# A change to a kernel

A Trainium2 kernel in raw Bass. Each change is traced through the code before it is run; then its result is given, and at the end why.

## The inputs

From the reference program:

~~~python
D_MODEL = 2048
BATCH = 1
SEQ = 512
DEPTH = 1
D_MIX = D_MODEL
SSM_WIDTH = D_MIX // 2
SSM_GROUP = 16
SSM_GROUPS = SSM_WIDTH // SSM_GROUP
SSM_STATE = 64
SSM_CHUNK = 128
DIFF_WIDTH = D_MIX // 4
DIFF_HEADS = 4
DIFF_HEAD_DIM = DIFF_WIDTH // (2 * DIFF_HEADS)
DIFF_V_DIM = 2 * DIFF_HEAD_DIM
XATTN_WIDTH = D_MIX - SSM_WIDTH - DIFF_WIDTH
XATTN_HEADS = 4
XATTN_HEAD_DIM = XATTN_WIDTH // XATTN_HEADS
MEM_TOKENS = 256
ROPE_THETA = 10000.0
Q_BLOCK = 128
NORM_EPS = 1e-6
MASK_VALUE = -1e30
_first_inputs = first_inputs
_narrow_inputs = first_inputs
DEPTH_2 = 2
CTX_LEN = 256
GRID_W = 64
D_MIX_2 = D_MODEL
HEAD_DIM = 128
ATTN_W = D_MIX_2 // 2
N_HEADS = ATTN_W // HEAD_DIM
N_KV_HEADS = 2
GQA_GROUP = N_HEADS // N_KV_HEADS
KV_W = N_KV_HEADS * HEAD_DIM
POOL_W = D_MIX_2 // 4
POOL_WINDOWS = (2, 4, 8, 16)
POOL_GROUPS = len(POOL_WINDOWS)
POOL_GC = POOL_W // POOL_GROUPS
FOURIER_W = D_MIX_2 - ATTN_W - POOL_W
FOURIER_GROUPS = 4
OFF_Q = 0
OFF_K = OFF_Q + ATTN_W
def setup_inputs(seed=0):
    out = dict(first_inputs(seed))
    for name, value in second_inputs(seed + 1).items():
        if name != "x":
            out[name + "_2"] = value
    return out
def setup_inputs(seed=0):
    import zlib
    import numpy as np
    out = dict(_drawn_inputs(seed))
    spreads = {}
    factors = {'b_glu': 4.925,
     'c_2': 8.0,
     'ctx_2': 8.0,
     'c_ctx_2': 8.0,
     'ada_w_2': 8.0,
     'ada_b_2': 53.067,
     'norm_g_2': 8.0,
     'w_in_2': 8.0,
     'q_norm_g_2': 64.0,
     'k_norm_g_2': 64.0,
     'pool_w_2': 8.0,
     'pool_scale_2': 8.0,
     'fourier_w_2': 8.0,
     'w_out_2': 8.0,
     'final_norm_g_2': 7.946}
    for name, (base, spread) in spreads.items():
        noise = np.random.default_rng([zlib.crc32(name.encode()), seed]).standard_normal(out[name].shape)
        drawn = base * np.exp(spread * noise) if base else spread * noise
        out[name] = __import__('jax').numpy.asarray(drawn.astype(out[name].dtype))
    for name, factor in factors.items():
        out[name] = (out[name] * factor).astype(out[name].dtype)
    return out
~~~

## The kernel

This version passes the check below. Parts that the changes do not touch are left out, as marked.

~~~python
import math
from contextlib import ExitStack
import numpy as np
import concourse.bass as bass
from concourse import mybir
F32 = mybir.dt.float32
F32R = mybir.dt.float32r
I32 = mybir.dt.int32
ALU = mybir.AluOpType
ACT = mybir.ActivationFunctionType
AX = mybir.AxisListType
P = 128
D = 2048
KC = D // P
T = 512
CT = 256
W = T + CT
TB = T // P
IN1 = 5120 // P
IN2 = 4608 // P
# ... lines 21 to 26 left out
LAYERS = 2
HEADS2, KV2 = 8, 2
# ... lines 29 to 39 left out
        self.h, self.base = handle, CREDIT
    def at(self, n):
        return self.base + n
class Steps:
    def __init__(self, eng, count):
        self.eng, self.count = eng, count
        self.n = count.base
        self.steps = 0
        self.sem, self.now = count.h, self.n
    def step(self):
        self.n = self.n + 1
        self.steps += 1
        self.sem, self.now = self.count.h, self.n
        return self.sem
    def tell(self, count, n):
        self.sem, self.now = count.h, count.at(n)
        return self.sem
# ... lines 57 to 69 left out
        self.sem, self.now = self.count.h, self.n
    def end(self):
        self.count.base = self.n
def first(i):
    return isinstance(i, int) and i == 0
def row(ap, n):
    if isinstance(n, int):
        return ap[n]
    return ap[bass.ds(n, 1)].rearrange("a p n -> (a p) n")
def program(nc, cp, const, rope2, cn_sn, cs, invcnt, pos, x_in, mem_in, ctx_in, w_in, w_mem, w_glu,
            w_out, w_in2, w_out2, ada_w, ssm_b, ssm_c, pool_w, four_w, out):
    ctx = ExitStack()
    with ctx:
        def sb(name, shape, dt=F32):
            return ctx.enter_context(nc.sbuf_tensor(name, shape, dt))
        counts = []
        def count(name):
            counts.append(Count(ctx.enter_context(nc.semaphore(name))))
            return counts[-1]
        def dram(name, shape):
            return nc.dram_tensor(name, shape, F32, kind="Internal").ap()
        h_hi = sb("h_hi", [P, KC, W], F32R)
        h_lo = sb("h_lo", [P, KC, W], F32R)
        w_hi = sb("w_hi", [P, 2, D], F32R)
        w_lo = sb("w_lo", [P, 2, D], F32R)
        raw = sb("raw", [P, 4, D])
        xw = sb("xw", [P, KC * W])
        ident = sb("ident_sb", [P, P])
# ... lines 98 to 101 left out
        wide = sb("wide", [P, 3 * W])
# ... lines 103 to 106 left out
        stat = sb("stat", [P, 32])
# ... lines 108 to 110 left out
        psum = [ctx.enter_context(nc.psum_tensor(f"ps{i}", [P, 1024], F32)) for i in range(4)]
        def bank(i):
            return psum[i // 2][:, (i % 2) * 512:(i % 2 + 1) * 512]
# ... lines 114 to 116 left out
        proj2 = dram("proj2", [IN2, P, W])
        resid = dram("resid", [KC, P, W])
        mixd = dram("mixd", [8, P, W])
# ... lines 120 to 124 left out
        loaded = [count(f"loaded{i}") for i in range(8)]
        stored = [count(f"stored{i}") for i in range(4)]
# ... lines 127 to 131 left out
        staged = count("staged")
        va, vp, vv = count("steps_act"), count("steps_pool"), count("steps_vec")
# ... lines 134 to 141 left out
        s_ready, neg_max, exp_done, p_ready, t_ready, t_out, o_ready, o_read = (
# ... lines 143 to 145 left out
        (rope_in, mix_in, sq_done, sums_done, root_done, qn_done, rot_done, rot_read, q_done, up_in, uf_in, cnt_in,
         pgate_in, fgate_in, pool_st, four_st, chan_done, y_copied, four_done, pooled, pool_done, p_tanh, f_tanh,
         pool_out, four_out, resid_in, resid_out, mixd_in, mixd_hi, mixd_lo) = (count(n) for n in (
             "rope_in", "mix_in", "sq_done", "sums_done", "root_done", "qn_done", "rot_done", "rot_read", "q_done",
             "up_in", "uf_in", "cnt_in", "pgate_in", "fgate_in", "pool_st", "four_st", "chan_done", "y_copied",
             "four_done", "pooled", "pool_done", "p_tanh", "f_tanh", "pool_out", "four_out", "resid_in", "resid_out",
# ... lines 152 to 157 stand in the diff
        tanh_g, silu_done = count("tanh_g"), count("silu_done")
        sq_added, s_act, s_vec, ssm_out, e_done, cz_done = (count(n) for n in (
            "sq_added", "s_act", "s_vec", "ssm_out", "e_done", "cz_done"))
        turn_in, turn_out = count("turn_in"), count("turn_out")
        half_used, half_hi, half_lo, quarter_lo = (count(n) for n in ("half_used", "half_hi", "half_lo", "quarter_lo"))
        row_sums, sums_read, inverted = count("row_sums"), count("sums_read"), count("inverted")
        m1, m2, m3, m4, m5, m6 = (count(f"stage{i}") for i in range(1, 7))
        def linear(iters, wslot, nk, h0, segs, per_slot=1, store=None, act_out=None, vec_out=None,
# ... lines 166 to 172 left out
            def accs(par):
                return [bank(2 * par + q)[:, 0:b - a] for q, (a, b) in enumerate(segs)]
            def stage(par):
# ... lines 176 to 284 left out
                    def _(pool):
                        side.gpsimd(pool)
# ... lines 287 to 325 left out
        def prime(sp, wslot):
            for n in range(4):
                sp.dma_start(raw[:, n, :], wslot(n)).then_inc(raw_full[n].h, 16)
# ... lines 329 to 699 left out
            def take(size):
                at[0] += size
                return xw[:, at[0] - size:at[0]]
# ... lines 703 to 1029 left out
            def end(self):
                for c in range(8):
                    loaded[c].base += 48
                for m in (m1, m2, m3, m4, m5, m6, tanh_g, silu_done):
                    m.base += 8
        def glu():
# ... lines 1036 to 1155 left out
            m3.base += 8
            m4.base += 16
            m5.base += 2
            mix_in.base += 48
# ... lines 1160 to 1184 stand in the diff
            mx, nm, sm, rs = ([stat[:, 4 * q + z:4 * q + z + 1] for q in range(2)] for z in range(4))
            scale = float(P) ** -0.5
            nkv = heads // group
            cuts = [(0, T)] + ([(T, W)] if qcols > T else [])
            with nc.Block() as block:
                @block.sync
                def _(sp):
                    for i in range(heads):
# ... lines 1193 to 1214 stand in the diff
                def _(pe):
                    def values(kv):
                        pe.wait_ge(loaded[4].h, loaded[4].at(16 * (kv + 1)))
                        pe.wait_ge(sums_read.h, sums_read.at(kv * group))
                        for c in range(nch):
                            ins = pe.transpose(t_ps[:, c * P:(c + 1) * P], v_t[:, c * P:(c + 1) * P], ident[:])
                        ins.then_inc(m3.h, 1)
                    def scores(g):
                        i, u_ = divmod(g, nu)
                        kv = i // group
                        q0, k0, nk = units[u_]
# ... lines 1226 to 1237 left out
                    for i in range(heads):
                        kv = i // group
# ... lines 1240 to 1266 left out
                def _(pool):
                    for g in range(total):
                        u_ = g % nu
                        pool.wait_ge(inverted.h, inverted.at(g + 1))
                        pool.wait_ge(row_sums.h, row_sums.at(g // nu))
                        q0 = units[u_][0]
                        pool.tensor_tensor(diag[:, q0:q0 + P], ident[:], rs[g % 2].to_broadcast([P, P]), ALU.mult).then_inc(p_ready.h, 1)
                @block.scalar
                def _(act):
                    def v_out(kv):
                        act.wait_ge(m3.h, m3.at(kv + 1))
                        act.wait_ge(o_ready.h, o_ready.at(kv * group))
                        act.activation(v_sb.rearrange("p c d -> p (c d)"), t_ps[:, 0:nkeys], ACT.Copy).then_inc(m4.h, 1)
                    def exp(g):
                        nk = units[g % nu][2]
                        act.wait_ge(neg_max.h, neg_max.at(g + 1))
                        act.wait_ge(t_ready.h, t_ready.at(g - 1))
                        act.wait_ge(inverted.h, inverted.at(g - 1))
                        act.activation(p_sb[g % 2][:, 0:nk], s_ps[g % 2][:, 0:nk], ACT.Exp, bias=nm[g % 2],
                                       scale=scale, accum_out=sm[g % 2]).then_inc(exp_done.h, 1)
# ... lines 1287 to 1289 left out
                    for i in range(heads):
                        for u_ in range(nu):
                            g = nu * i + u_
                            if g + 2 < total:
# ... lines 1294 to 1306 stand in the diff
                        act.activation(h_hi[:, chunk0 + i, 0:qcols], res, ACT.Copy).then_inc(m6.h, 1)
                @block.vector
                def _(dve):
                    st = Steps(dve, vv)
                    def peak(g):
                        nk = units[g % nu][2]
                        dve.wait_ge(s_ready.h, s_ready.at(g + 1))
                        dve.tensor_reduce(mx[g % 2], s_ps[g % 2][:, 0:nk], AX.X, ALU.max).then_inc(st.step(), 1)
                        dve.wait_ge(st.sem, st.now)
                        dve.tensor_scalar(nm[g % 2], mx[g % 2], -scale, None, ALU.mult).then_inc(st.tell(neg_max, g + 1), 1)
                    def low(i):
                        dve.wait_ge(m6.h, m6.at(i + 1))
                        dve.tensor_tensor(h_lo[:, chunk0 + i, 0:qcols], res, h_hi[:, chunk0 + i, 0:qcols].bitcast(F32),
                                          ALU.subtract).then_inc(st.step(), 1)
                        dve.wait_ge(st.sem, st.now)
                    peak(0)
                    peak(1)
                    for i in range(heads):
                        for u_ in range(nu):
                            g = nu * i + u_
                            q0, k0, nk = units[u_]
                            dve.wait_ge(exp_done.h, exp_done.at(g + 1))
                            dve.wait_ge(p_ready.h, p_ready.at(g - 1))
                            dve.reciprocal(rs[g % 2], sm[g % 2]).then_inc(inverted.h, 1)
                            dve.wait_ge(t_ready.h, t_ready.at(g + 1))
                            if u_ == 0:
                                dve.wait_ge(o_ready.h, o_ready.at(i))
                            dve.tensor_copy(pt[:, k0 // P:(k0 + nk) // P, q0:q0 + P],
                                            t_ps[:, 0:nk].rearrange("p (c q) -> p c q", q=P)).then_inc(t_out.h, 1)
                            if g + 2 < total:
                                peak(g + 2)
                        dve.wait_ge(m1.h, m1.at(i + 1))
                        dve.scalar_tensor_tensor(th, th, 1.0, g_sb, ALU.add, ALU.mult).then_inc(st.tell(m2, i + 1), 1)
# ... lines 1340 to 1349 stand in the diff
                        dve.wait_ge(o_ready.h, o_ready.at(i + 1))
                        dve.scalar_tensor_tensor(res, o_ps[:, 0:qcols], 0.5, th, ALU.mult, ALU.mult).then_inc(m5.h, 1)
                    low(heads - 1)
                    st.end()
# ... lines 1354 to 1358 left out
            loaded[5].base += 16 * heads
            for s in (s_ready, neg_max, exp_done, inverted, p_ready, t_ready, t_out):
                s.base += total
            for s in (o_ready, row_sums, sums_read, m1, m2, m5, m6):
# ... lines 1363 to 1372 stand in the diff
            o_sb = [raw1[:, (3 + h) * T:(4 + h) * T] for h in range(4)]
            at = [0]
            def take(size):
                at[0] += size
                return xw[:, at[0] - size:at[0]]
            q_sb, k_sb, v_t, qr, kr, rq, rk, r2 = (take(T) for _ in range(8))
            v_sb = take(T).rearrange("p (c d) -> p c d", d=P)
            p_sb = [[take(T) for _ in range(2)] for _ in range(2)]
            w_sb = [take(T) for _ in range(2)]
            wt = take(TB * T).rearrange("p (c q) -> p c q", c=TB)
            g_sb, th, sq, rt, res = (take(T) for _ in range(5))
            s_ps = [[bank(0), bank(1)], [bank(2), bank(3)]]
            t_ps, o_ps, r_ps, v_ps = bank(4), bank(5), bank(6), bank(7)
            scale = 64.0 ** -0.5
# ... lines 1387 to 1406 left out
                    def scores(i, b):
                        pe.wait_ge(exp_done.h, exp_done.at(2 * (4 * i + b) - 2))
                        for c in range(2):
                            ins = pe.matmul(s_ps[b % 2][c][:, 0:(b + 1) * P], qr[64 * c:64 * c + 64, b * P:(b + 1) * P],
                                            kr[64 * c:64 * c + 64, 0:(b + 1) * P], start=True, stop=True)
                        ins.then_inc(s_ready.h, 1)
# ... lines 1413 to 1458 left out
                    def turned(i, b):
                        act.wait_ge(t_ready.h, t_ready.at(4 * i + b + 1))
                        if b == 0:
                            act.wait_ge(o_ready.h, o_ready.at(i))
                        act.activation(wt[:, 0:b + 1, b * P:(b + 1) * P],
                                       t_ps[:, 0:(b + 1) * P].rearrange("p (c q) -> p c q", q=P), ACT.Copy).then_inc(t_out.h, 1)
# ... lines 1465 to 1471 left out
                    def v_out(i):
                        act.wait_ge(m3.h, m3.at(i + 1))
                        act.wait_ge(o_ready.h, o_ready.at(i))
                        act.activation(v_sb.rearrange("p c d -> p (c d)"), v_ps, ACT.Copy).then_inc(m4.h, 1)
# ... lines 1476 to 1481 left out
                    def high(i):
                        act.wait_ge(m5.h, m5.at(i + 1))
                        act.activation(h_hi[:, 8 + i, 0:T], res, ACT.Copy).then_inc(m6.h, 1)
# ... lines 1485 to 1511 left out
                    def low(i):
                        pool.wait_ge(m6.h, m6.at(i + 1))
                        pool.tensor_tensor(h_lo[:, 8 + i, 0:T], res, h_hi[:, 8 + i, 0:T].bitcast(F32), ALU.subtract).then_inc(mixd_lo.h, 1)
# ... lines 1515 to 1642 left out
            def end(self):
                for c in (ctx_sq, ctx_added, ctx_scaled, ctx_hi, ctx_low):
                    c.base += KC
                ctx_sum.base += 1
                ctx_root.base += 1
        def out_projection(weights, base, segs, gate_layer, then=None, side=None):
# ... lines 1649 to 1704 left out
        def projections(l):
# ... lines 1706 to 1729 left out
            stage = [xw[:, q * W:(q + 1) * W] for q in range(2)]
            q_next, k_next, v_next = (xw[:, q * W:(q + 1) * W] for q in (13, 14, 15))
            at = [2 * W]
            def take(size):
                at[0] += size
                return xw[:, at[0] - size:at[0]]
# ... lines 1736 to 1739 left out
            q_sb = [take(W) for _ in range(4)]
            sq, root, turned = take(W), take(W), take(T)
# ... lines 1742 to 1745 left out
            sums = [take(pad) for _ in range(2)]
            y_sum, y = take(8 * P), take(12 * P)
# ... lines 1748 to 1753 stand in the diff
            pool_ps, f_lat, f_ctx = psum[2], bank(7), bank(6)[:, 0:CT]
            nch = width // P
            f_scale = [0.5 / math.sqrt(T * P), 0.5 / math.sqrt(CT * P)]
            def accs(n, segs):
                return [bank(2 * n + q)[:, 0:b - a] for q, (a, b) in enumerate(segs)]
# ... lines 1759 to 1764 left out
            with nc.Block() as block:
                @block.sync
                def _(sp):
# ... lines 1768 to 1783 left out
                    for iters, n0, segs, kind in parts:
# ... lines 1785 to 1831 left out
                        def mix_turn(c):
# ... lines 1833 to 1857 left out
                            else:
# ... lines 1859 to 1864 left out
                                sp.dma_start(f_gate[:, 0:width], proj2[24 + g][:, 0:width]).then_inc(fgate_in.h, 16)
                        turns(st, iters, body, kind)
                        before = segs
                    for n in (34, 35):
                        sp.wait_ge(staged.h, staged.at(n + 1))
                        sp.dma_start(proj2[n][:, 0:width], stage[n % 2][:, 0:width]).then_inc(stored[n % 2].h, 16)
                    sp.wait_ge(pool_st.h, pool_st.at(64))
                    sp.wait_ge(four_st.h, four_st.at(64))
                @block.scalar
                def _(act):
                    st = Steps(act, va)
# ... lines 1876 to 1884 stand in the diff
                    act.activation(rms, bank(4), ACT.Sqrt, bias=lam[:, 7:8], scale=1.0 / D).then_inc(rms_ready.h, 1)
                    if l:
                        act.wait_ge(sum_ready.h, sum_ready.at(2))
                        act.activation(rms_c, sums_c, ACT.Sqrt, bias=lam[:, 7:8], scale=1.0 / D).then_inc(rms_ready.h, 1)
                    else:
# ... lines 1890 to 1894 left out
                        act.activation(rms, sum_ps, ACT.Sqrt, bias=lam[:, 7:8], scale=1.0 / D).then_inc(rms_ready.h, 1)
# ... lines 1896 to 1961 left out
                def _(dve):
# ... lines 1963 to 1973 left out
                    def low(k):
                        if not low_on_pool(k):
                            dve.wait_ge(hi_ready.h, hi_ready.at(k + 1))
                            dve.scalar_tensor_tensor(h_lo[:, k, 0:T], xk[:, k, 0:T], shift_at(k), h_hi[:, k, 0:T].bitcast(F32),
                                                     ALU.add, ALU.subtract).then_inc(low_ready_v.h, 1)
# ... lines 1979 to 1995 left out
                    dve.tensor_tensor(w_lo[:, 1, :], raw[:, 3, :], w_hi[:, 1, :].bitcast(F32), ALU.subtract).then_inc(lo_done.h, 1)
                    if l:
# ... lines 1998 to 2003 stand in the diff
                                n = n0 + 4 * i + j
                                dve.wait_ge(hi_done.h, hi_done.at(n + 1))
                                dve.tensor_tensor(w_lo[:, j % 2, :], raw[:, j, :], w_hi[:, j % 2, :].bitcast(F32),
                                                  ALU.subtract).then_inc(lo_done.h, 1)
                                if kind == "ctx":
                                    for k in range(4 * j, 4 * j + 4):
# ... lines 2010 to 2015 stand in the diff
                                    mix_turn(4 * i + j - 2)
                        def qk_turn(i, j, s):
# ... lines 2018 to 2056 left out
                        def mix_turn(c):
# ... lines 2058 to 2097 left out
                            else:
# ... lines 2099 to 2104 left out
                                dve.scalar_tensor_tensor(pt_, pool_ps[:, 0:width], col("pool_scale", 4 * l + g), pt_,
                                                         ALU.mult, ALU.mult).then_inc(st.tell(pool_out, g + 1), 1)
                                dve.wait_ge(f_tanh.h, f_tanh.at(g + 1))
                                dve.scalar_tensor_tensor(ft_, ft_, 1.0, f_gate[:, 0:width], ALU.add, ALU.mult).then_inc(st.step(), 1)
# ... lines 2109 to 2112 left out
                                    dve.scalar_tensor_tensor(th_, f_ctx.rearrange("p (z a) -> p a z", z=2), f_scale[1], th_,
                                                             ALU.mult, ALU.mult).then_inc(st.step(), 1)
                                th_ = f_th[:, 0:T].rearrange("p (a r) -> p a r", r=4)
# ... lines 2116 to 2121 stand in the diff
                def _(pool):
                    pool.wait_ge(hi_done.h, hi_done.at(2))
                    pool.tensor_tensor(w_lo[:, 1, :], raw[:, 1, :], w_hi[:, 1, :].bitcast(F32), ALU.subtract).then_inc(lo_done.h, 1)
# ... lines 2125 to 2276 left out
            for q in range(2):
                stored[q].base += 16 * IN2 // 2
            for q in range(4):
                q_in[q].base += 48
# ... lines 2281 to 2287 stand in the diff
            with nc.Block() as block:
                @block.tensor
                def _(pe):
                    pe.matmul(bank(0), ones[:], acc_sq[:, 0:T], start=True, stop=False)
                    pe.matmul(bank(0), ones[:], tmp[:, 0:T], start=False, stop=True).then_inc(m3.h, 1)
                @block.scalar
                def _(act):
                    act.wait_ge(m3.h, m3.at(1))
                    act.activation(tmp[:, 0:T], bank(0), ACT.Sqrt, bias=lam[:, 7:8], scale=1.0 / D).then_inc(m4.h, 1)
# ... lines 2297 to 2307 left out
                def _(sp):
                    for q in range(4):
                        sp.wait_ge(m1.h, m1.at(4 * q + 4))
                        sp.dma_start(out[:, 4 * q:4 * q + 4, :], xk[:, 4 * q:4 * q + 4, 0:T]).then_inc(m2.h, 16)
                    sp.wait_ge(m2.h, m2.at(64))
# ... lines 2313 to 2315 left out
        linear(2, lambda n: row(w_mem, n), KC, 0, [(T, W)], store=lambda n: row(mkv, n), primed=True, side=prep,
               then=lambda n: w_glu[n])
# ... lines 2318 to 2324 left out
        def first_layer(j):
            return row(w_in2, j) if j < 2 else x_in[:, 4 * (j - 2):4 * (j - 1), :].rearrange("p k n -> p (k n)")
        out_projection(w_out, 0, [(0, T)], None, then=first_layer, side=ctx_side)
        ctx_side.end()
        both = [(0, T), (T, W)]
# ... lines 2330 to 2346 stand in the diff
    return np.asarray(a, np.float32).reshape(n, P).T
def _blocks(w):
# ... lines 2349 to 2353 left out
def _constants():
    f = np.float32
    ident = np.eye(P, dtype=f)
# ... lines 2357 to 2396 left out
    parts = {
        "norm_pre": _cols(v["norm_pre"][0], 16), "norm_post": _cols(v["norm_post"][0], 16),
        "norm_mem": _cols(v["norm_mem"][0], 16),
        "norm_g": np.concatenate([_cols(v["norm_g_2"][l], 16) for l in range(2)], 1),
        "final": _cols(v["final_norm_g_2"], 16),
        "qk_gain": np.concatenate([np.concatenate([np.repeat(v["q_norm_g_2"][l][:, None], 8, 1),
# ... lines 2403 to 2453 left out
~~~

## The check

Each version is built for the chip and then run in the instruction-level simulator with its race detector on. The run must end, and the outputs must be finite and agree with the reference within bounds. A version can fail by a data race, a semaphore race, a deadlock, NaN or inf, wrong values, a read of memory that it has not written, or a refusal by the build. The simulator fills memory that was never written with NaN and refuses most reads of bytes that still belong to an earlier tile.

## Change 1, to the kernel above

~~~diff
--- before.py
+++ after.py
@@ -152,6 +152,8 @@
              "mixd_in", "mixd_hi", "mixd_lo"))
         low_ready, low_ready_v = count("low_ready"), count("low_ready_v")
         odd_copied, shifted = count("odd_copied"), count("shifted")
+        t_ready_b, t_out_b, pt_hi_a, pt_hi_b, v_high, v_split, res_done, res_hi, res_lo, gate_tanh = (count(n) for n in (
+            "t_ready_b", "t_out_b", "pt_hi_a", "pt_hi_b", "v_high", "v_split", "res_done", "res_hi", "res_lo", "gate_tanh"))
         row_out = [count(f"row_out{i}") for i in range(4)]
         ctx_sq, ctx_added, ctx_sum, ctx_root, ctx_scaled, ctx_hi, ctx_low = (count(n) for n in (
             "ctx_sq", "ctx_added", "ctx_sum", "ctx_root", "ctx_scaled", "ctx_hi", "ctx_low"))
@@ -1160,25 +1162,20 @@
             chan_done.base += 2
             y_copied.base += 2
             four_st.base += 32
-        def attention(heads, group, units, nkeys, qcols, q_src, k_src, v_src, g_src, chunk0, then, mixed=False):
+        def attention(heads, group, units, nkeys, qcols, q_src, k_src, v_src, g_src, chunk0, then):
             nch = nkeys // P
             at = [0]
             def take(size):
                 at[0] += size
                 return xw[:, at[0] - size:at[0]]
-            th, res, g_sb = take(W if mixed else qcols)[:, 0:qcols], take(W if mixed else qcols)[:, 0:qcols], take(qcols)
-            if mixed:
-                q_sb, k_sb, v_t = ([xw[:, q * W:q * W + n]] for q, n in ((13, qcols), (14, nkeys), (15, nkeys)))
-                v_t = v_t[0]
-            else:
-                q_sb, k_sb, v_t = [take(qcols)], [take(nkeys)], take(nkeys)
+            th, res, g_sb = take(qcols), take(qcols), take(qcols)
+            q_sb, k_sb, v_t = [take(qcols)], [take(nkeys)], take(nkeys)
             q_sb += [wide[:, 0:qcols]]
             k_sb += [wide[:, W:W + nkeys]]
             diag = wide[:, 2 * W:2 * W + qcols]
             v_sb = take(nkeys).rearrange("p (c d) -> p c d", d=P)
             p_sb = [take(nkeys) for _ in range(2)]
             pt = take(nch * qcols).rearrange("p (c q) -> p c q", c=nch)
-            mix_sb = take(qcols) if mixed else None
             s_ps, t_ps, o_ps = [psum[0], psum[1]], psum[2], psum[3]
             nu = len(units)
             total = nu * heads
@@ -1193,22 +1190,15 @@
                         kv = i // group
                         if i > 1:
                             sp.wait_ge(s_ready.h, s_ready.at(nu * (i - 1)))
-                        if i or not mixed:
-                            sp.dma_start(q_sb[i % 2], q_src(i)).then_inc(loaded[i % 2].h, 16)
-                        if i % group == 0 and (i or not mixed):
+                        sp.dma_start(q_sb[i % 2], q_src(i)).then_inc(loaded[i % 2].h, 16)
+                        if i % group == 0:
                             if kv > 1:
                                 sp.wait_ge(s_ready.h, s_ready.at(nu * group * (kv - 1)))
                             sp.dma_start(k_sb[kv % 2], k_src(kv)).then_inc(loaded[2 + kv % 2].h, 16)
                             sp.wait_ge(m3.h, m3.at(kv))
                             sp.dma_start(v_t, v_src(kv)).then_inc(loaded[4].h, 16)
-                        if mixed and i == 1:
-                            for q in range(2):
-                                sp.wait_ge(stored[q].h, stored[q].at(0))
                         sp.wait_ge(m2.h, m2.at(i))
                         sp.dma_start(g_sb, g_src(i)).then_inc(loaded[5].h, 16)
-                        if mixed:
-                            sp.wait_ge(mixd_lo.h, mixd_lo.at(i))
-                            sp.dma_start(mix_sb, mixd[i][:, 0:qcols]).then_inc(mixd_in.h, 16)
                         if i == 0:
                             prime(sp, then)
                 @block.tensor
@@ -1294,13 +1284,7 @@
                                 exp(g + 2)
                         act.wait_ge(loaded[5].h, loaded[5].at(16 * (i + 1)))
                         act.wait_ge(m5.h, m5.at(i))
-                        if mixed and i == 0:
-                            for q in range(2):
-                                act.wait_ge(stored[q].h, stored[q].at(0))
                         act.activation(th, g_sb, ACT.Tanh, scale=0.5).then_inc(m1.h, 1)
-                        if mixed:
-                            act.wait_ge(mixd_in.h, mixd_in.at(16 * (i + 1)))
-                            act.activation(h_hi[:, 8 + i, 0:qcols], mix_sb, ACT.Copy).then_inc(mixd_hi.h, 1)
                         if (i + 1) % group == 0 and i + 1 < heads:
                             v_out(i // group + 1)
                         act.wait_ge(m5.h, m5.at(i + 1))
@@ -1340,10 +1324,6 @@
                         dve.wait_ge(st.sem, st.now)
                         dve.wait_ge(row_sums.h, row_sums.at(i + 1))
                         dve.tensor_tensor(th, th, t_ps[:, 0:qcols], ALU.mult).then_inc(st.tell(sums_read, i + 1), 1)
-                        if mixed:
-                            dve.wait_ge(mixd_hi.h, mixd_hi.at(i + 1))
-                            dve.tensor_tensor(h_lo[:, 8 + i, 0:qcols], mix_sb, h_hi[:, 8 + i, 0:qcols].bitcast(F32),
-                                              ALU.subtract).then_inc(mixd_lo.h, 1)
                         if i:
                             low(i - 1)
                         dve.wait_ge(st.sem, st.now)
@@ -1363,10 +1343,245 @@
                 s.base += heads
             m3.base += nkv
             m4.base += nkv
-            if mixed:
-                mixd_in.base += 16 * heads
-                mixd_hi.base += heads
-                mixd_lo.base += heads
+        def layer_attention(l, then):
+            width = T if l == LAYERS - 1 else W
+            group = HEADS2 // KV2
+            latent = [(b * P, 0, W) for b in range(TB)]
+            units = latent if width == T else latent[0:2] + [(T, T, CT), (T + P, T, CT)] + latent[2:4]
+            nu = len(units)
+            pairs = nu // 2
+            total = nu * HEADS2
+            scale = float(P) ** -0.5
+            def at_w(q):
+                return xw[:, q * W:(q + 1) * W]
+            q_sb, k_sb, v_t = [at_w(13), wide[:, 0:W]], [at_w(14), wide[:, W:2 * W]], [at_w(15), at_w(10)]
+            g_sb, p_sb, mix_sb = [at_w(5), at_w(6)], [at_w(q) for q in (7, 8, 9)], at_w(11)
+            hi_flat, lo_flat = (w[:].rearrange("p a n -> p (a n)") for w in (w_hi, w_lo))
+            pt_hi, pt_lo = ([w[:, q * 2 * W:(q + 1) * 2 * W].rearrange("p (c n) -> p c n", c=6) for q in range(2)]
+                            for w in (hi_flat, lo_flat))
+            v_hi, v_lo = (w[:, 4 * W:5 * W].rearrange("p (c d) -> p c d", d=P) for w in (hi_flat, lo_flat))
+            s_ps, t_a, t_b = [psum[0], psum[1]], bank(4), bank(5)[:, 0:CT]
+            o_ps = [bank(6)[:, 0:CT], bank(7)[:, 0:CT]]
+            v_cuts = ((0, 4, t_a), (4, 6, t_b))
+            ring = 4
+            mx, nm, sm, rs = ([stat[:, 4 * z + q:4 * z + q + 1] for q in range(ring)] for z in range(4))
+            v_unit = nu * group
+            def of(g):
+                return (g // nu,) + units[g % nu]
+            def wide_ahead(g):
+                return sum(of(m)[3] == W for m in range(g))
+            with nc.Block() as block:
+                @block.sync
+                def _(sp):
+                    for i in range(HEADS2):
+                        if i:
+                            if i > 1:
+                                sp.wait_ge(s_ready.h, s_ready.at(nu * (i - 1)))
+                            sp.dma_start(q_sb[i % 2][:, 0:width], proj2[i][:, 0:width]).then_inc(loaded[i % 2].h, 16)
+                        if i == 1:
+                            sp.dma_start(k_sb[1], proj2[9]).then_inc(loaded[3].h, 16)
+                            sp.wait_ge(m3.h, m3.at(1))
+                            sp.dma_start(v_t[1], proj2[11]).then_inc(loaded[4].h, 16)
+                        if i == HEADS2 - 2:
+                            for q in range(2):
+                                sp.wait_ge(stored[q].h, stored[q].at(0))
+                        if i > 1:
+                            sp.wait_ge(res_lo.h, res_lo.at(pairs * (i - 1)))
+                        sp.dma_start(g_sb[i % 2][:, 0:width], proj2[28 + i][:, 0:width]).then_inc(loaded[5 + i % 2].h, 16)
+                        sp.wait_ge(mixd_lo.h, mixd_lo.at(i))
+                        sp.dma_start(mix_sb[:, 0:width], mixd[i][:, 0:width]).then_inc(mixd_in.h, 16)
+                        if i == 0:
+                            prime(sp, then)
+                @block.tensor
+                def _(pe):
+                    def scores(g):
+                        i, q0, k0, nk = of(g)
+                        kv = i // group
+                        if g % nu == 0:
+                            pe.wait_ge(loaded[i % 2].h, loaded[i % 2].at(16 * (i // 2 + 1)))
+                            pe.wait_ge(loaded[2 + kv].h, loaded[2 + kv].at(16))
+                        pe.wait_ge(exp_done.h, exp_done.at(g - 1))
+                        for a in range(0, nk, T):
+                            b = min(nk, a + T)
+                            ins = pe.matmul(s_ps[g % 2][:, a:b], q_sb[i % 2][:, q0:q0 + P], k_sb[kv][:, k0 + a:k0 + b],
+                                            start=True, stop=True)
+                        ins.then_inc(s_ready.h, 1)
+                    def values(kv):
+                        pe.wait_ge(loaded[4].h, loaded[4].at(16 * (kv + 1)))
+                        for a, b, dst in v_cuts:
+                            for c in range(a, b):
+                                ins = pe.transpose(dst[:, (c - a) * P:(c - a + 1) * P], v_t[kv][:, c * P:(c + 1) * P], ident[:])
+                        ins.then_inc(m3.h, 1)
+                    def turned(g):
+                        nk = of(g)[3]
+                        pe.wait_ge(p_ready.h, p_ready.at(g + 1))
+                        pe.wait_ge(t_out.h, t_out.at(g))
+                        pe.wait_ge(v_split.h, v_split.at(1 if g <= v_unit else 2))
+                        p_ = p_sb[g % 3]
+                        for c in range(min(4, nk // P)):
+                            ins = pe.transpose(t_a[:, c * P:(c + 1) * P], p_[:, c * P:(c + 1) * P], ident[:])
+                        ins.then_inc(t_ready.h, 1)
+                        if nk == W:
+                            pe.wait_ge(t_out_b.h, t_out_b.at(wide_ahead(g)))
+                            for c in range(4, 6):
+                                ins = pe.transpose(t_b[:, (c - 4) * P:(c - 3) * P], p_[:, c * P:(c + 1) * P], ident[:])
+                            ins.then_inc(t_ready_b.h, 1)
+                    def weighted(pr):
+                        i, q0, k0, nk = of(2 * pr + 1)
+                        pe.wait_ge(v_split.h, v_split.at(i // group + 1))
+                        pe.wait_ge(t_out.h, t_out.at(2 * pr + 2))
+                        pe.wait_ge(t_out_b.h, t_out_b.at(wide_ahead(2 * pr + 2)))
+                        pe.wait_ge(res_done.h, res_done.at(pr - 1))
+                        nch = nk // P
+                        for c in range(nch):
+                            vc = k0 // P + c
+                            x_hi, x_lo = pt_hi[pr % 2][:, c, :], pt_lo[pr % 2][:, c, :]
+                            pe.matmul(o_ps[pr % 2], v_hi[:, vc, :], x_hi, start=c == 0, stop=False)
+                            pe.matmul(o_ps[pr % 2], v_hi[:, vc, :], x_lo, start=False, stop=False)
+                            ins = pe.matmul(o_ps[pr % 2], v_lo[:, vc, :], x_hi, start=False, stop=c == nch - 1)
+                        ins.then_inc(o_ready.h, 1)
+                    scores(0)
+                    scores(1)
+                    values(0)
+                    for g in range(total):
+                        if g + 2 < total:
+                            scores(g + 2)
+                        turned(g)
+                        if g and g % 2 == 0:
+                            weighted(g // 2 - 1)
+                        if g == v_unit:
+                            pe.wait_ge(t_out.h, t_out.at(g + 1))
+                            pe.wait_ge(t_out_b.h, t_out_b.at(wide_ahead(g + 1)))
+                            values(1)
+                    weighted(total // 2 - 1)
+                @block.gpsimd
+                def _(pool):
+                    def mixed(i):
+                        pool.wait_ge(mixd_hi.h, mixd_hi.at(i + 1))
+                        pool.tensor_tensor(h_lo[:, 8 + i, 0:width], mix_sb[:, 0:width], h_hi[:, 8 + i, 0:width].bitcast(F32),
+                                           ALU.subtract).then_inc(mixd_lo.h, 1)
+                    def low(pr):
+                        i, q0, k0, nk = of(2 * pr)
+                        pool.wait_ge(res_hi.h, res_hi.at(pr + 1))
+                        pool.tensor_tensor(h_lo[:, i, q0:q0 + CT], g_sb[i % 2][:, q0:q0 + CT], h_hi[:, i, q0:q0 + CT].bitcast(F32),
+                                           ALU.subtract).then_inc(res_lo.h, 1)
+                    for g in range(total):
+                        p_ = p_sb[g % 3][:, 0:of(g)[3]]
+                        pool.wait_ge(inverted.h, inverted.at(g + 1))
+                        pool.tensor_scalar(p_, p_, rs[g % ring], None, ALU.mult).then_inc(p_ready.h, 1)
+                        if g % 2 and g > 4:
+                            low((g - 5) // 2)
+                        if g % nu == 2:
+                            mixed(g // nu)
+                    low(total // 2 - 2)
+                    low(total // 2 - 1)
+                @block.scalar
+                def _(act):
+                    def exp(g):
+                        nk = of(g)[3]
+                        act.wait_ge(neg_max.h, neg_max.at(g + 1))
+                        act.wait_ge(t_ready.h, t_ready.at(g - 2))
+                        act.wait_ge(t_ready_b.h, t_ready_b.at(wide_ahead(g - 2)))
+                        act.activation(p_sb[g % 3][:, 0:nk], s_ps[g % 2][:, 0:nk], ACT.Exp, bias=nm[g % ring],
+                                       scale=scale, accum_out=sm[g % ring]).then_inc(exp_done.h, 1)
+                    def v_out(kv):
+                        act.wait_ge(m3.h, m3.at(kv + 1))
+                        act.wait_ge(o_ready.h, o_ready.at(kv * group * pairs))
+                        for a, b, src in v_cuts:
+                            act.activation(v_hi[:, a:b, :], src.rearrange("p (c d) -> p c d", d=P), ACT.Copy).then_inc(v_high.h, 1)
+                    def high(g):
+                        nk = of(g)[3]
+                        pr, o = g // 2, (g % 2) * P
+                        act.wait_ge(t_ready.h, t_ready.at(g + 1))
+                        if g % 2 == 0:
+                            act.wait_ge(o_ready.h, o_ready.at(pr - 1))
+                        na = min(4, nk // P)
+                        act.activation(pt_hi[pr % 2][:, 0:na, o:o + P], t_a[:, 0:na * P].rearrange("p (c q) -> p c q", q=P),
+                                       ACT.Copy).then_inc(pt_hi_a.h, 1)
+                        if nk == W:
+                            act.wait_ge(t_ready_b.h, t_ready_b.at(wide_ahead(g + 1)))
+                            act.activation(pt_hi[pr % 2][:, 4:6, o:o + P], t_b.rearrange("p (c q) -> p c q", q=P),
+                                           ACT.Copy).then_inc(pt_hi_b.h, 1)
+                    def result_high(pr):
+                        i, q0, k0, nk = of(2 * pr)
+                        act.wait_ge(res_done.h, res_done.at(pr + 1))
+                        act.activation(h_hi[:, i, q0:q0 + CT], g_sb[i % 2][:, q0:q0 + CT], ACT.Copy).then_inc(res_hi.h, 1)
+                    def mixed(i):
+                        act.wait_ge(mixd_in.h, mixd_in.at(16 * (i + 1)))
+                        act.activation(h_hi[:, 8 + i, 0:width], mix_sb[:, 0:width], ACT.Copy).then_inc(mixd_hi.h, 1)
+                    exp(0)
+                    exp(1)
+                    v_out(0)
+                    for g in range(total):
+                        high(g)
+                        if g == v_unit:
+                            v_out(1)
+                        if g + 2 < total:
+                            exp(g + 2)
+                        if g % nu == 2:
+                            mixed(g // nu)
+                        if g % 2 and g > 2:
+                            result_high((g - 3) // 2)
+                    result_high(total // 2 - 1)
+                @block.vector
+                def _(dve):
+                    st = Steps(dve, vv)
+                    def peak(g):
+                        nk = of(g)[3]
+                        dve.wait_ge(s_ready.h, s_ready.at(g + 1))
+                        dve.tensor_reduce(mx[g % ring], s_ps[g % 2][:, 0:nk], AX.X, ALU.max).then_inc(st.step(), 1)
+                        dve.wait_ge(st.sem, st.now)
+                        dve.tensor_scalar(nm[g % ring], mx[g % ring], -scale, None, ALU.mult).then_inc(st.tell(neg_max, g + 1), 1)
+                    def invert(g):
+                        dve.wait_ge(exp_done.h, exp_done.at(g + 1))
+                        dve.wait_ge(p_ready.h, p_ready.at(g - 3))
+                        dve.reciprocal(rs[g % ring], sm[g % ring]).then_inc(inverted.h, 1)
+                    def v_low(kv):
+                        for q, (a, b, src) in enumerate(v_cuts):
+                            dve.wait_ge(v_high.h, v_high.at(2 * kv + q + 1))
+                            dve.tensor_tensor(v_lo[:, a:b, :], src.rearrange("p (c d) -> p c d", d=P), v_hi[:, a:b, :].bitcast(F32),
+                                              ALU.subtract).then_inc(v_split.h if q else st.step(), 1)
+                    def low(g):
+                        nk = of(g)[3]
+                        pr, o = g // 2, (g % 2) * P
+                        na = min(4, nk // P)
+                        dve.wait_ge(pt_hi_a.h, pt_hi_a.at(g + 1))
+                        dve.tensor_tensor(pt_lo[pr % 2][:, 0:na, o:o + P], t_a[:, 0:na * P].rearrange("p (c q) -> p c q", q=P),
+                                          pt_hi[pr % 2][:, 0:na, o:o + P].bitcast(F32), ALU.subtract).then_inc(t_out.h, 1)
+                        if nk == W:
+                            dve.wait_ge(pt_hi_b.h, pt_hi_b.at(wide_ahead(g + 1)))
+                            dve.tensor_tensor(pt_lo[pr % 2][:, 4:6, o:o + P], t_b.rearrange("p (c q) -> p c q", q=P),
+                                              pt_hi[pr % 2][:, 4:6, o:o + P].bitcast(F32), ALU.subtract).then_inc(t_out_b.h, 1)
+                    def result(pr):
+                        i, q0, k0, nk = of(2 * pr)
+                        dve.wait_ge(loaded[5 + i % 2].h, loaded[5 + i % 2].at(16 * (i // 2 + 1)))
+                        dve.wait_ge(o_ready.h, o_ready.at(pr + 1))
+                        x = g_sb[i % 2][:, q0:q0 + CT]
+                        dve.scalar_tensor_tensor(x, o_ps[pr % 2], 0.5, x, ALU.mult, ALU.mult).then_inc(res_done.h, 1)
+                    peak(0)
+                    peak(1)
+                    invert(0)
+                    invert(1)
+                    v_low(0)
+                    for g in range(total):
+                        if g + 2 < total:
+                            peak(g + 2)
+                        low(g)
+                        if g == v_unit:
+                            v_low(1)
+                        if g + 2 < total:
+                            invert(g + 2)
+                        if g % 2 and g > 2:
+                            result((g - 3) // 2)
+                    result(total // 2 - 1)
+                    st.end()
+            for s, v in ((loaded[0], 64), (loaded[1], 64), (loaded[2], 16), (loaded[3], 16), (loaded[4], 32), (loaded[5], 64),
+                         (loaded[6], 64), (mixd_in, 16 * HEADS2), (mixd_hi, HEADS2), (mixd_lo, HEADS2), (s_ready, total),
+                         (neg_max, total), (exp_done, total), (inverted, total), (p_ready, total), (t_ready, total), (t_out, total),
+                         (pt_hi_a, total), (t_ready_b, wide_ahead(total)), (t_out_b, wide_ahead(total)),
+                         (pt_hi_b, wide_ahead(total)), (v_high, 4), (v_split, 2), (m3, 2), (o_ready, total // 2),
+                         (res_done, total // 2), (res_hi, total // 2), (res_lo, total // 2)):
+                s.base += v
         def diff_attention():
             cos1, sin1 = wide[:, 0:T], wide[:, T:2 * T]
             mask_sb = raw1[:, 2 * T:2 * T + P]
@@ -1748,6 +1963,7 @@
             up, uf = take(pad), take(W)
             cnt, f_gate, f_th = (wide[:, q * W:(q + 1) * W] for q in range(3))
             p_gate = cnt
+            gates = 28
             p_th = [sums[g % 2] for g in range(4)]
             pl = [sums[1 - g % 2] for g in range(4)]
             stat_ps, rot_ps = psum[2], bank(6)
@@ -1876,9 +2092,11 @@
                     def read_out(n, par, segs_):
                         act.wait_ge(w_used.h, w_used.at(n + 1))
                         act.wait_ge(stored[par].h, stored[par].at(8 * (n - par)))
+                        gate = isinstance(n, int) and n >= gates
                         for a_, (a, b) in zip(accs(par, segs_), segs_):
-                            ins = act.activation(stage[par][:, a:b], a_, ACT.Copy)
-                        ins.then_inc(staged.h, 1)
+                            ins = act.activation(stage[par][:, a:b], a_, ACT.Tanh, scale=0.5) if gate else \
+                                act.activation(stage[par][:, a:b], a_, ACT.Copy)
+                        ins.then_inc(gate_tanh.h if gate else staged.h, 1)
                     act.wait_ge(raw_full[1].h, raw_full[1].at(16))
                     act.activation(w_hi[:, 1, :], raw[:, 1, :], ACT.Copy).then_inc(hi_done.h, 1)
                     act.wait_ge(sum_ready.h, sum_ready.at(1))
@@ -1998,6 +2216,13 @@
                         dve.wait_ge(rms_ready.h, rms_ready.at(2))
                         dve.reciprocal(inv_c, rms_c).then_inc(st.step(), 1)
                         dve.wait_ge(st.sem, st.now)
+                    def gate_out(n):
+                        par, w_ = n % 2, parts[-1][2]
+                        dve.wait_ge(gate_tanh.h, gate_tanh.at(n - gates + 1))
+                        for q, (a_, (a, b)) in enumerate(zip(accs(par, w_), w_)):
+                            t_ = stage[par][:, a:b]
+                            ins = dve.scalar_tensor_tensor(t_, t_, 1.0, a_, ALU.add, ALU.mult)
+                            ins.then_inc(staged.h if q == len(w_) - 1 else st.step(), 1)
                     for iters, n0, segs, kind in parts:
                         def body(i):
                             for j in range(4):
@@ -2010,6 +2235,8 @@
                                         context_scaled(dve, k, xk[:, k, T:W], inv_c, l)
                                     for k in range(4 * j, 4 * j + 4):
                                         context_low(dve, k, xk[:, k, T:W], l)
+                                if kind == "mix" and n > gates:
+                                    gate_out(n - 1)
                                 if kind == "qk":
                                     qk_turn(i, j, 4 * i + j)
                                 if kind == "mix":
@@ -2116,6 +2343,7 @@
                                 dve.scalar_tensor_tensor(th_, f_lat.rearrange("p (r a) -> p a r", r=4), f_scale[0], th_,
                                                          ALU.mult, ALU.mult).then_inc(st.tell(four_out, g + 1), 1)
                         turns(st, iters, body, kind, 5 if kind == "qk" else 0)
+                    gate_out(IN2 - 1)
                     dve.wait_ge(st.sem, st.now)
                     st.end()
                 @block.gpsimd
@@ -2281,7 +2509,7 @@
                 q_out[q].base += 48 if q < 2 else 32
             for s, v in ((rope_in, 32), (mix_in, 64), (sq_done, 12), (sums_done, 12), (root_done, 11), (qn_done, 11),
                          (rot_done, 11), (rot_read, 10), (q_done, 10), (up_in, 64 * len(tok)), (uf_in, 64), (cnt_in, 64),
-                         (pgate_in, 64), (fgate_in, 64), (pool_st, 64), (four_st, 64), (chan_done, 4), (odd_copied, 4), (y_copied, 4),
+                         (pgate_in, 64), (fgate_in, 64), (gate_tanh, IN2 - gates), (pool_st, 64), (four_st, 64), (chan_done, 4), (odd_copied, 4), (y_copied, 4),
                          (four_done, 4), (pooled, 4), (pool_done, 4), (p_tanh, 4), (f_tanh, 4), (pool_out, 4), (four_out, 4)):
                 s.base += v
         def final_norm():
@@ -2330,17 +2558,7 @@
         for l in range(LAYERS):
             last = l == LAYERS - 1
             projections(l)
-            units = [(b * P, 0, W) for b in range(TB)]
-            if not last:
-                units[0:0] = [(T, T, CT)]
-                units[5:5] = [(T + P, T, CT)]
-            width = T if last else W
-            def gate(h):
-                return row(proj2, h + 28)[:, 0:width]
-            def query(h):
-                return row(proj2, h)[:, 0:width]
-            attention(HEADS2, HEADS2 // KV2, units, W, width, query, lambda kv: proj2[8 + kv], lambda kv: proj2[10 + kv],
-                      gate, 0, lambda n: row(w_out2, n + 16 * l), mixed=True)
+            layer_attention(l, lambda n: row(w_out2, n + 16 * l))
             out_projection(w_out2, 16 * l, [(0, T)] if last else both, l, then=None if last else lambda n: row(w_in2, n + IN2))
         final_norm()
 def _cols(a, n):
~~~

### Trace

1. Hunks in order.
   - Ten new counters: `t_ready_b` … `gate_tanh`.
   - `attention` loses `mixed`: the fixed xw slots, `mix_sb`, the `stored` waits, the mixd traffic and its base bumps.
   - New `layer_attention`: xw slots 5–11 and 13–15, `wide` 0..2W, `w_hi`/`w_lo` as probability and value storage, banks 0–3 scores, 4–5 transposes, 6–7 outputs, `stat` columns 0–15, `loaded[0..6]`.
   - `projections`: tiles n ≥ 28 read out as Tanh by ScalarE with `gate_tanh`; `gate_out` on VectorE then signals `staged`.
   - The layer loop calls `layer_attention`.

2. Sizes. `w_hi` is `[P, 2, D]`, 4096 elements per partition. Two pt halves end at 4W = 3072 and v ends at 5W = 3840, so they fit. `raw`, which `prime` fills at i = 0, is another tensor. `wide` holds 3W; 2W is used. The score tile is 768 wide, cut at 512, so each matmul stays in one bank; `t_a` fills bank 4 and `t_b` half of bank 5.

3. Old `attention`, non-mixed caller: `if i or not mixed` was always true there, so its loads are unchanged. The removed waits on `stored` belonged only to the mixed path. Does the new path still need them? `stage` is xw slots 0 and 1, and the new block touches neither. For gate loads, `act.wait_ge(stored[par].h, stored[par].at(8 * (n - par)))` at n = 34 and 35 needs 272 on each counter: 17 stores, covering tiles up to 33. Tiles 34 and 35 are loaded at i = 6 and 7, and `if i == HEADS2 - 2` waits for both counters first. Covered.

4. Prefetched q, k and v sit in slots 13, 14, 15 (`q_next, k_next, v_next`), matching `q_sb[0]`, `k_sb[0]`, `v_t[0]`. Loads per counter: `loaded[0]` and `loaded[1]` 4 each, `[2]` and `[3]` 1, `[4]` 2, `[5]` and `[6]` 4. The bumps 64, 64, 16, 16, 32, 64, 64 agree once the prefetches count, as the old code's numbering also counted them.

5. Gate arithmetic. Stored value is (tanh(x/2) + 1)·x; `result` multiplies by o and 0.5, which is silu(x)·o. Does the accumulator survive until `gate_out`? VectorE reads `accs` after `gate_tanh`, and only then increments `staged`. The tensor engine's wait before reusing that parity is left out; the printed signal that frees a readout is `staged`, now given after the last reader. The two ScalarE segments complete in its strict FIFO, which the Trainium skill's PSUM page states.

6. Can `staged` be incremented by two engines out of order? ScalarE gives counts 1..28, VectorE 29..36. `gate_out(28)` waits for `gate_tanh` 1, which ScalarE signals after readout 27. Ordered. `gate_out(n - 1)` runs in turn n after the w_lo write of n, and tile 35 follows the loop. With `n > gates`, turns 29..35 cover 28..34. The position of ScalarE's `read_out` against its mix turn is left out, so a cycle there cannot be tested.

7. Score ring. `scores(g)` waits `exp_done.at(g - 1)`, so exp g−2 has left the same pair of banks, and peak g−2 precedes that exp through `neg_max`. `p_sb[g % 3]`: exp g waits `t_ready.at(g - 2)` and `t_ready_b`, hence turned(g−3) finished. `rs[g % 4]`: invert g waits `p_ready.at(g - 3)`, pool g−4 done. `sm[g % 4]`: exp g follows turned(g−3), whose `p_ready` implies invert g−4 done earlier. For g = 0 the operand is −3 below base; `p_ready.base` has already grown by the earlier non-mixed attention, so no negative count follows. `res_done.at(-1)` on a new counter needs a credit of one; another fresh counter, `exp_done`, uses −2 in `diff_attention`.

8. Transpose banks. turned(g) waits `t_out.at(g)` and `t_out_b.at(wide_ahead(g))`. VectorE's low waits for `pt_hi_a`/`pt_hi_b`, so both readers are past. With layer 0, units are latent 0,1, context, context, latent 2,3: wide_ahead(2) = 2, wide_ahead(4) = 2, wide_ahead(6) = 4, and context units skip bank 5 consistently on all three engines.

9. pt halves and outputs. high(g), even, waits `o_ready.at(pr - 1)`: weighted(pr−2) has finished with that half. weighted(pr) waits `t_out` 2pr+2 and `res_done.at(pr - 1)`, so result(pr−2) has read the bank. Pairs have q0 of (0,128), (512,640), (256,384), so a 256-wide result is contiguous; context uses vc 4, 5 with pt rows 0, 1.

10. Value change, v_unit = 24 (layer 0) or 16. At g = 24 the tensor engine issues scores(26), turned(24), weighted(11), then waits t_out 25 and runs values(1). Does VectorE reach low(24)? It does peak(26) first, whose scores need only exp 24; low(24) needs high(24), which precedes `v_out(1)` on ScalarE. `v_out(1)` waits `o_ready` 12, that is weighted(11), the last user of old v. turned(25) waits `v_split` 2. exp(26) follows `v_out(1)` and invert(26) follows `v_low(1)`, so no cycle.

11. Loading loop. g(i) waits `res_lo.at(pairs * (i - 1))`: the Pool call for the last pair of head i−2 occurs at unit nu(i−1)+3. mixd(i) waits Pool's mixed(i−1) at nu(i−1)+2. q(i+1) is queued behind both but needed only near nu(i+1). At i = 1 the queue waits for m3 1, which `values(0)` gives early. ScalarE's mixed(i) comes after high(g) and, where there is one, exp(g + 2) of its turn, Pool's after its scaling; that exp needs turned(g - 1) and scores(g + 2) and peak(g + 2), which are issued before turned(g) and low(g), so no cycle.

12. Tails, total 48: tensor engine weighted(22) at g = 46, then 23; VectorE result(22) at g = 47, then 23; ScalarE likewise; Pool low(21) at 47, then 22, 23. Each counter bump matches: `v_high` 4, `v_split` 2, m3 2.

13. Operands. Pool touches only SBUF. VectorE instructions each have at most one PSUM input. PSUM writes come only from the tensor engine. Each output bank starts a group with `start=c == 0` alone, so the `has_written` rule of the Trainium skill's PSUM page holds. The split drops only lo·lo.

14. Weighing: no printed line leaves a reuse unordered or a wait unmet. The riskiest new access is the second PSUM read in `gate_out`, closed by `staged` moving to its last instruction. The remaining doubt is the hidden turn order in `projections`. A pass is expected.

Verdict before the run: it passes the check (chance of passing: 78 in 100).

### Result

The version passed the check. It also gave the right result on a Trainium2 chip.

## Why change 1 passed

A near version failed with a data race:

~~~text
PsumBankConflict: PSUM bank conflict (core 0): PE WRITE(ps2) and the earlier DVE READ(ps2) both use PSUM bank 5, partitions 0-31, and nothing orders them: the earlier instruction is DVE instruction #1376 and engine PE is only synchronized with DVE instructions through #1374.
Prior Instruction I-17145 : DVE TensorTensor wait:S[v_high]>=5 out=[dt.float32r@w_lo_set+3072:[[4096, 128], [1, 256]]] in=[dt.float32@ps2_set+768:[[1024, 128], [1, 256]], dt.float32@w_hi_set+3072:[[4096, 128], [1, 256]]] op=AluOpType.subtract  update:S[steps_vec]++1
[cut]
~~~

From that version to this one (the hunks that bear on the fault; 4 others are left out):

~~~diff
--- before.py
+++ after.py
@@ -1363,8 +1363,8 @@
             s_ps, t_a, t_b = [psum[0], psum[1]], bank(4), bank(5)[:, 0:CT]
             o_ps = [bank(6)[:, 0:CT], bank(7)[:, 0:CT]]
-            v_ps = [bank(q)[:, CT:2 * CT] for q in (5, 6, 7)]
+            v_cuts = ((0, 4, t_a), (4, 6, t_b))
             ring = 4
             mx, nm, sm, rs = ([stat[:, 4 * z + q:4 * z + q + 1] for q in range(ring)] for z in range(4))
-            v_unit = nu * (group - 1) + 2
+            v_unit = nu * group
             def of(g):
                 return (g // nu,) + units[g % nu]
@@ -1409,6 +1409,7 @@
                     def values(kv):
                         pe.wait_ge(loaded[4].h, loaded[4].at(16 * (kv + 1)))
-                        for c in range(6):
-                            ins = pe.transpose(v_ps[c // 2][:, (c % 2) * P:(c % 2 + 1) * P], v_t[kv][:, c * P:(c + 1) * P], ident[:])
+                        for a, b, dst in v_cuts:
+                            for c in range(a, b):
+                                ins = pe.transpose(dst[:, (c - a) * P:(c - a + 1) * P], v_t[kv][:, c * P:(c + 1) * P], ident[:])
                         ins.then_inc(m3.h, 1)
                     def turned(g):
@@ -1416,4 +1417,5 @@
                         pe.wait_ge(p_ready.h, p_ready.at(g + 1))
                         pe.wait_ge(t_out.h, t_out.at(g))
+                        pe.wait_ge(v_split.h, v_split.at(1 if g <= v_unit else 2))
                         p_ = p_sb[g % 3]
                         for c in range(min(4, nk // P)):
@@ -1449,4 +1451,6 @@
                             weighted(g // 2 - 1)
                         if g == v_unit:
+                            pe.wait_ge(t_out.h, t_out.at(g + 1))
+                            pe.wait_ge(t_out_b.h, t_out_b.at(wide_ahead(g + 1)))
                             values(1)
                     weighted(total // 2 - 1)
@@ -1535,9 +1538,8 @@
                         dve.reciprocal(rs[g % ring], sm[g % ring]).then_inc(inverted.h, 1)
                     def v_low(kv):
-                        dve.wait_ge(v_high.h, v_high.at(kv + 1))
-                        for q in range(3):
-                            ins = dve.tensor_tensor(v_lo[:, 2 * q:2 * q + 2, :], v_ps[q].rearrange("p (c d) -> p c d", d=P),
-                                                    v_hi[:, 2 * q:2 * q + 2, :].bitcast(F32), ALU.subtract)
-                            ins.then_inc(v_split.h if q == 2 else st.step(), 1)
+                        for q, (a, b, src) in enumerate(v_cuts):
+                            dve.wait_ge(v_high.h, v_high.at(2 * kv + q + 1))
+                            dve.tensor_tensor(v_lo[:, a:b, :], src.rearrange("p (c d) -> p c d", d=P), v_hi[:, a:b, :].bitcast(F32),
+                                              ALU.subtract).then_inc(v_split.h if q else st.step(), 1)
                     def low(g):
                         nk = of(g)[3]
~~~

The place most easily broken is the shared use of bank 5 for the V split and for transposed probabilities. In the near version, `values` put V into `bank(q)[:, CT:2 * CT]` for banks 5, 6 and 7, beside `t_b` in the other columns of bank 5. `turned` waited on `t_out` and `t_out_b`, but on nothing from `v_low`.

The message's read has offset 768 in ps2 (bank 5, column 256) and writes `w_lo` at 3072, so it is the first instruction of a `v_low` call. At the start of the block VectorE issues `invert(0)`, `invert(1)`, then `v_low(0)`. PE ordered only through #1374 therefore fits `turned(0)`, reached through `p_ready`. The only writes of `turned` to bank 5 are its `t_b` transposes; the part of the message shown does not print the PE instruction.

The rule comes from the message and the Trainium skill's PSUM page: engines must be ordered per bank and quadrant, even at disjoint columns.

This version places V in `t_a` and `t_b`, and `pe.wait_ge(v_split.h, v_split.at(1 if g <= v_unit else 2))` holds `turned` until the last `v_low` read. For the second V, the `t_out` and `t_out_b` waits before `values(1)` protect the opposite direction. The near version on a chip: not run.

The trace in hindsight. The forecast was right. 

Steps 8 and 10 carried the transpose banks. Step 10 named `v_split` only for turned(25), and step 8 named only `t_out` and `t_out_b`. The hand-over from `v_low(0)` to `turned(0)`, where the near version failed, was never tested, and step 14 picked `gate_out` as riskiest instead.

Step 7 guessed at the credit and at the earlier attention call. The message's `S[v_high]>=5` for the near version's `v_high.at(kv + 1)`, taken as kv = 0 in layer 0, gives a starting credit of 4, enough for −3 and −1. Steps 6 and 14 left open the turn order in left-out lines; the pass settles that for the simulator, and the chip run gave the right result.

To carry over. When a PSUM bank and quadrant are shared between a one-off staging use and a repeated use, check the first repeated write as well as the later change-over: it must be ordered after the staging's last reader on another engine, even where the columns differ.
